# A change to a kernel

A Trainium2 kernel in Tile. Each change is traced through the code before it is run; then its result is given, and at the end why.

## The inputs

From the reference program:

~~~python
D_MODEL = 2048
BATCH = 1
SEQ = 512
DEPTH = 1
GRID_W = 64
MIX_DIM = D_MODEL
CONV_DIM = MIX_DIM // 2
NA_HEADS = 16
NA_HEAD_DIM = 64
NA_DIM = NA_HEADS * NA_HEAD_DIM
CONV_K = 31
WIN_H = 8
WIN_W = 16
IN_COLS = 2 * CONV_DIM + 3 * NA_DIM
D_FF = 5632
FFN_K = 3
EPS = 1e-6
kernel_name = "hybrid_conformer_conv_natten_convffn"
_drawn_inputs = setup_inputs
def setup_inputs(seed: int = 0) -> dict:
    key = jax.random.key(seed)
    ks = jax.random.split(key, 18)
    L = DEPTH
    def nrm(k, shape, scale):
        return jax.random.normal(k, shape, jnp.float32) * scale
    return {
        "x": nrm(ks[0], (BATCH, SEQ, D_MODEL), 1.0),
        "attn_norm_g": 1.0 + nrm(ks[1], (L, D_MODEL), 0.02),
        "w_in": nrm(ks[2], (L, D_MODEL, IN_COLS), D_MODEL ** -0.5),
        "conv_dw_w": nrm(ks[3], (L, CONV_K, CONV_DIM), CONV_K ** -0.5),
        "conv_dw_b": nrm(ks[4], (L, CONV_DIM), 0.02),
        "conv_ln_g": 1.0 + nrm(ks[5], (L, CONV_DIM), 0.02),
        "conv_ln_b": nrm(ks[6], (L, CONV_DIM), 0.02),
        "rpb": nrm(ks[7], (L, NA_HEADS, 2 * WIN_H - 1, 2 * WIN_W - 1), 0.1),
        "conv_out_g": 1.0 + nrm(ks[8], (L, CONV_DIM), 0.02),
        "na_out_g": 1.0 + nrm(ks[9], (L, NA_DIM), 0.02),
        "w_out": nrm(ks[10], (L, MIX_DIM, D_MODEL), MIX_DIM ** -0.5),
        "ffn_norm_g": 1.0 + nrm(ks[11], (L, D_MODEL), 0.02),
        "w_up": nrm(ks[12], (L, D_MODEL, 2 * D_FF), D_MODEL ** -0.5),
        "ffn_dw_w": nrm(ks[13], (L, FFN_K, 2 * D_FF), FFN_K ** -0.5),
        "ffn_dw_b": nrm(ks[14], (L, 2 * D_FF), 0.02),
        "w_down": nrm(ks[15], (L, D_FF, D_MODEL), D_FF ** -0.5),
        "final_norm_g": 1.0 + nrm(ks[16], (D_MODEL,), 0.02),
    }
def setup_inputs(seed=0):
    import zlib
    import numpy as np
    out = dict(_drawn_inputs(seed))
    spreads = {}
    factors = {'conv_dw_b': 2.711,
     'conv_ln_g': 4.234,
     'conv_ln_b': 4.912,
     'conv_out_g': 5.575,
     'na_out_g': 5.259,
     'ffn_norm_g': 5.03,
     'ffn_dw_b': 5.051,
     'final_norm_g': 2.902}
    for name, (base, spread) in spreads.items():
        noise = np.random.default_rng([zlib.crc32(name.encode()), seed]).standard_normal(out[name].shape)
        drawn = base * np.exp(spread * noise) if base else spread * noise
        out[name] = __import__('jax').numpy.asarray(drawn.astype(out[name].dtype))
    for name, factor in factors.items():
        out[name] = (out[name] * factor).astype(out[name].dtype)
    return out
~~~

## The kernel

This version passes the check below.

~~~python
from contextlib import ExitStack, contextmanager
import numpy as np
import concourse.bass as bass
import concourse.tile as tile
from concourse import mybir
from concourse.masks import make_identity
from concourse._compat import with_exitstack
F32 = mybir.dt.float32
F32R = mybir.dt.float32r
AF = mybir.ActivationFunctionType
ALU = mybir.AluOpType
AX = mybir.AxisListType
P = 128
D = 2048
S = 512
GW = 64
CONV = 1024
HEADS = 16
DH = 64
NA = 1024
CK = 31
WH = 8
WW = 16
FF = 5632
EPS = 1e-6
KD = D // P
NC_ = CONV // P
NP_ = HEADS // 2
NF = FF // P
U = 8
PAD = CK // 2
KW = 32
BLK = 16
NB = GW // BLK
KC0 = [0, 8, 24, 32]
H = S // 2
CH = 4
NCH = NF // CH
NT = 79
NR = 7
AHEAD = 3
STAT_AT = 1
IDLE = 9
NW = 4
NEG = -1.0e30
ORDER = "aaqaqaqaaqaqaqqq"
NORM_AT = 5
RA_AFTER = 5
PCOLS = [("g1", KD), ("dww", NC_ * CK), ("dwb", NC_), ("lng", NC_), ("lnb", NC_), ("cog", NC_),
         ("nag", NC_), ("g2", KD), ("fww", 2 * NF * 3), ("fwb", 2 * NF), ("g3", KD)]
POFF = {}
_o = 0
for _n, _w in PCOLS:
    POFF[_n] = _o
    _o += _w
NPAR = _o
@with_exitstack
def layer(ctx: ExitStack, tc: tile.TileContext, xT, w_in, w_out, w_up, w_down, par, tab, out):
    nc = tc.nc
    consts = ctx.enter_context(tc.tile_pool(name="consts", bufs=1))
    wpool = ctx.enter_context(tc.tile_pool(name="w", bufs=3))
    tp = ctx.enter_context(tc.tile_pool(name="t", bufs=NT))
    sm = ctx.enter_context(tc.tile_pool(name="sm", bufs=2))
    dram = ctx.enter_context(tc.tile_pool(name="dram", bufs=1, space=bass.MemoryType.DRAM))
    psm = ctx.enter_context(tc.tile_pool(name="psm", bufs=3, space=bass.MemoryType.PSUM))
    psa = ctx.enter_context(tc.tile_pool(name="psa", bufs=1, space=bass.MemoryType.PSUM))
    @contextmanager
    def shifted(by):
        at = tc.cur_priority
        tc.cur_priority = max(at + by, 0)
        yield
        tc.cur_priority = at + (tc.cur_priority - max(at + by, 0))
    def t2(name, dt=F32):
        return tp.tile([P, S], dt, tag="t2k", name=name)
    def t4(shape, name):
        return wpool.tile(shape, F32, tag="raw", name=name, bufs=NR)
    pin = tc.keep_in_program_order
    g1 = consts.tile([P, KD], F32, name="g1")
    pin(nc.scalar.dma_start(g1, par[:, POFF["g1"]:POFF["g1"] + KD]))
    prm = consts.tile([P, NPAR], F32, name="prm")
    def pc(name, i):
        o = POFF[name] + i
        return prm[:, o:o + 1]
    ones = consts.tile([P, P], F32, name="ones")
    nc.vector.memset(ones, 1.0)
    ident = consts.tile([P, P], F32, name="ident")
    make_identity(nc, ident)
    def raw_unit(src, n):
        raw = t4([P, U * P], "raw")
        return raw, nc.sync.dma_start(raw[:, :n], src)
    def parts(raw, n):
        hi = wpool.tile([P, U * P], F32R, tag="whi", name="whi", bufs=NW)
        lo = wpool.tile([P, U * P], F32R, tag="wlo", name="wlo", bufs=NW)
        i = nc.scalar.activation(hi[:, :n], raw[:, :n], AF.Copy)
        j = nc.vector.tensor_sub(lo[:, :n], raw[:, :n], hi[:, :n].bitcast(F32))
        return hi, lo, i, j
    def unit(src, n):
        return parts(raw_unit(src, n)[0], n)[:2]
    def mm3(ps, w, wk, mh, ml, start, stop):
        hi, lo = w[:2]
        a = slice(wk * P, (wk + 1) * P)
        nc.tensor.matmul(ps, hi[:, a], mh, start=start, stop=False)
        nc.tensor.matmul(ps, hi[:, a], ml, start=False, stop=False)
        return nc.tensor.matmul(ps, lo[:, a], mh, start=False, stop=stop)
    steps, asteps = [], []
    def tick(behind):
        for todo in (steps, asteps):
            while todo:
                try:
                    with tc.issue_after(behind.ins):
                        next(todo[0])
                    break
                except StopIteration:
                    todo.pop(0)
    plan, made = [], []
    def weights():
        at = weights.at
        weights.at += 1
        while len(made) < min(at + 1 + AHEAD, len(plan)):
            made.append(plan[len(made)]())
        return made[at]
    weights.at = 0
    def split(src, g, name):
        h, l = t2(name + "h", F32R), t2(name + "l", F32R)
        nc.scalar.activation(h, src, AF.Copy, scale=g)
        nc.vector.scalar_tensor_tensor(l, src, g, h.bitcast(F32), op0=ALU.mult, op1=ALU.subtract)
        return h, l
    def sum_sq(acc, src, first, to=slice(0, S)):
        if first:
            nc.scalar.activation(acc, src, AF.Square)
        else:
            q = t2("sq")[:, to]
            nc.scalar.activation(q, src, AF.Square)
            nc.vector.tensor_add(acc, acc, q)
    def rsqrt_steps(accs, n, name, to=slice(0, S), keep=True):
        if not isinstance(accs, tuple):
            accs = accs,
        m = (to.stop - to.start) // P
        ps = psa.tile([P, 2, S], F32, tag="sc", name="st")[:, 0]
        for i in range(m):
            for acc in accs:
                nc.tensor.matmul(ps[:, i:i + 1], acc[:, to.start + i * P:to.start + (i + 1) * P], ones[:, 0:1],
                                 start=acc is accs[0], stop=acc is accs[-1])
        v, r, y = (sm.tile([P, S // P], F32, tag="rs" + c, name="rs" + c)[:, :m] for c in "vry")
        nc.vector.tensor_scalar(v, ps[:, :m], 1.0 / n, EPS, op0=ALU.mult, op1=ALU.add)
        nc.scalar.activation(r, v, AF.Sqrt)
        nc.vector.reciprocal(r, r)
        nc.vector.scalar_tensor_tensor(y, r, -0.5, r, op0=ALU.mult, op1=ALU.mult)
        nc.vector.tensor_mul(y, y, v)
        nc.vector.scalar_tensor_tensor(y, y, 1.5, r, op0=ALU.add, op1=ALU.mult)
        dg = t2("dg")
        for i in range(m):
            nc.vector.tensor_scalar(dg[:, i * P:(i + 1) * P], ident, y[:, i:i + 1], None, op0=ALU.mult)
        yield
        ps = psa.tile([P, 2, S], F32, tag="sc", name="st")[:, 0]
        nc.tensor.matmul(ps[:, :m * P], ones, dg[:, :m * P], start=True, stop=True)
        if not keep:
            return ps[:, :m * P]
        res = t2(name)
        nc.scalar.activation(res[:, to], ps[:, :m * P], AF.Copy)
        return res
    def rsqrt_value(g):
        while True:
            try:
                next(g)
            except StopIteration as e:
                return e.value
    xs, x1 = [], []
    acc1 = t2("acc1")
    early = [[], []]
    def piece(u, j, c0, c1):
        if c0 == 0:
            early[j].append((t4([P, U * P], "raw"), wpool.tile([P, U * P], F32R, tag="whi", name="whi", bufs=NW),
                             wpool.tile([P, U * P], F32R, tag="wlo", name="wlo", bufs=NW)))
        n = (NC_, 0)[j]
        raw, hi, lo = (t[:, c0 * P:c1 * P] for t in early[j][u])
        pin(nc.sync.dma_start(raw, w_in[n, :, (u * U + c0) * P:(u * U + c1) * P]))
        pin(nc.scalar.activation(hi, raw, AF.Copy))
        pin(nc.vector.tensor_sub(lo, raw, hi.bitcast(F32)))
    idle = consts.tile([P, 1], F32, name="idle")
    pin(nc.scalar.activation(idle, ones[:, 0:1], AF.Square))
    ps = psa.tile([P, S], F32, tag="po", name="idle")
    for _ in range(IDLE):
        pin(nc.tensor.matmul(ps[:, :P], ones, ones, start=True, stop=True))
    pieces = {k: [(u, j, c0, c1) for j in range(2)]
              for k, u, c0, c1 in ((0, 0, 0, 2), (2, 0, 2, 4), (4, 0, 4, 8), (6, 1, 0, 4), (9, 1, 4, 8))}
    for k in range(KD):
        x1.append(t2("x"))
        last = pin(nc.sync.dma_start(x1[k], xT[k]))
        h, l = t2("xh", F32R), t2("xl", F32R)
        pin(nc.scalar.activation(h, x1[k], AF.Copy, scale=g1[:, k:k + 1]))
        pin(nc.vector.scalar_tensor_tensor(l, x1[k], g1[:, k:k + 1], h.bitcast(F32), op0=ALU.mult, op1=ALU.subtract))
        xs.append((h, l))
        for c in pieces.get(k, ()):
            piece(*c)
    with tc.issue_after(last.ins):
        nc.sync.dma_start(prm, par)
    a_, q_ = iter(range(NC_)), iter(range(NP_))
    for step in ORDER:
        i = next(a_ if step == "a" else q_)
        for n in ((NC_ + i, i) if step == "a" else (2 * NC_ + j * NP_ + i for j in range(3))):
            for u in range(KD // U):
                plan.append(lambda n=n, u=u: unit(w_in[n, :, u * U * P:(u + 1) * U * P], U * P))
    del plan[:4]
    for half in range(2):
        for d in range(KD):
            plan.append(lambda half=half, d=d: unit(w_out[half, d], U * P))
    rstd, late = [], []
    def stats1():
        for k in range(KD):
            sum_sq(acc1, x1[k], k == 0)
            if k % 4 == 3:
                yield
        for _ in range(STAT_AT):
            yield
        rstd.append((yield from rsqrt_steps(acc1, D, "rstd1")))
    steps.append(stats1())
    def project(n):
        ps = psm.tile([P, S], F32, tag="mm", name="pj")
        for u in range(KD // U):
            w = weights()
            for k in range(U):
                kk = u * U + k
                m = mm3(ps, w, k, xs[kk][0], xs[kk][1], kk == 0, kk == KD - 1)
            tick(m)
            while late and rstd:
                late.pop(0)()
        return ps
    def project_first():
        while len(made) < AHEAD:
            made.append(plan[len(made)]())
        both = [psa.tile([P, S], F32, tag="tr", name="pj", bufs=2) for _ in range(2)]
        for kk in range(KD):
            for j in range(2):
                m = mm3(both[j], early[j][kk // U][1:], kk % U, xs[kk][0], xs[kk][1], kk == 0, kk == KD - 1)
            if kk % 4 == 3:
                tick(m)
        return both
    ys, ypair = [], []
    def glu(i):
        pg, pv = project_first() if i == 0 else (project(NC_ + i), project(i))
        late.append(lambda: gated(i, pg, pv))
    def gated(i, pg, pv):
        g = t2("gate")
        nc.vector.tensor_mul(g, pg, rstd[0])
        nc.scalar.activation(g, g, AF.Sigmoid)
        nc.vector.tensor_mul(g, g, rstd[0])
        h = t2("ch")
        nc.vector.tensor_mul(h, pv, g)
        with shifted(600):
            if i % 2 == 0:
                ypair.append(t4([P, 2, S], "y"))
            y = ypair[-1][:, i % 2]
            o = POFF["dww"] + i * CK
            nc.vector.tensor_scalar(y, h, prm[:, o + PAD:o + PAD + 1], pc("dwb", i), op0=ALU.mult, op1=ALU.add)
            for j in range(CK):
                if j != PAD:
                    a, b = max(PAD - j, 0), S + min(PAD - j, 0)
                    nc.vector.scalar_tensor_tensor(y[:, a:b], h[:, a + j - PAD:b + j - PAD], prm[:, o + j:o + j + 1],
                                                   y[:, a:b], op0=ALU.mult, op1=ALU.add)
            ys.append(y)
    ma, ra = [], []
    def group_a():
        yield
        yield
        acc = t2("acc")
        nc.vector.tensor_add(acc, ys[0], ys[1])
        for i in range(2, NC_):
            nc.vector.tensor_add(acc, acc, ys[i])
        yield
        ps = psa.tile([P, 2, S], F32, tag="sc", name="st")[:, 0]
        nc.tensor.matmul(ps, ones, acc, start=True, stop=True)
        mu = t2("mu")
        nc.vector.tensor_scalar(mu, ps, 1.0 / CONV, None, op0=ALU.mult)
        acc = t2("acc")
        for i in range(NC_):
            nc.vector.tensor_sub(ys[i], ys[i], mu)
            sum_sq(acc, ys[i], i == 0)
        yield
        yield
        r = yield from rsqrt_steps(acc, CONV, "rln")
        acc = t2("acc")
        for i in range(NC_):
            nc.vector.tensor_mul(ys[i], ys[i], r)
            nc.scalar.activation(ys[i], ys[i], AF.Silu, scale=pc("lng", i), bias=pc("lnb", i))
            ma.append(split(ys[i], pc("cog", i), "ma"))
        for i in range(NC_):
            sum_sq(acc, ys[i], i == 0)
        for _ in range(RA_AFTER):
            yield
        ra.append((yield from rsqrt_steps(acc, CONV, "ra")))
    aos = []
    acc_na = t2("accna")
    def grid(t, c0, w):
        return t.rearrange("p (r c) -> p r c", c=GW)[:, :, c0:c0 + w]
    def qkv(p):
        got = []
        for j, nm in enumerate("qkv"):
            ps = project(2 * NC_ + j * NP_ + p)
            if nm == "q":
                t = t2(nm)
                by = "p (r b c) -> p r b c"
                nc.vector.tensor_mul(t.rearrange("p (b r c) -> p r b c", b=NB, r=WH),
                                     ps.rearrange(by, b=NB, r=WH), rstd[0].rearrange(by, b=NB, r=WH))
            elif nm == "k":
                t = t2(nm)
                nc.vector.tensor_mul(t, ps, rstd[0])
            else:
                t = [t2("vw").rearrange("p (b k) -> p b k", b=2) for _ in range(NB // 2)]
                for b in range(NB):
                    nc.vector.tensor_mul(t[b // 2][:, b % 2].rearrange("p (r c) -> p r c", c=KW), grid(ps, KC0[b], KW),
                                         grid(rstd[0], KC0[b], KW))
            got.append(t)
        return got
    def attend(p, q, k, v):
        hps = [slice(j * DH, (j + 1) * DH) for j in range(2)]
        vt = []
        for half in range(2):
            ps = psa.tile([P, 4, P], F32, tag="tr", name="trv", bufs=2)
            for c in range(4):
                nc.tensor.transpose(ps[:, c, :], v[half][:, c // 2, c % 2 * P:(c % 2 + 1) * P], ident)
            t = t2("vt").rearrange("p (c k) -> p c k", c=4)
            nc.scalar.activation(t, ps, AF.Copy)
            vt.append(t)
        po = psa.tile([P, S], F32, tag="po", name="po")
        soft = []
        def scores(b0):
            both = psa.tile([P, 2, 2, 2 * P], F32, tag="sc", name="sc")
            for i in range(2):
                b = b0 + i
                for j, hp in enumerate(hps):
                    m = nc.tensor.matmul(both[:, j, i, :], q[hp, b * P:(b + 1) * P], grid(k, KC0[b], KW)[hp],
                                         start=True, stop=True)
                    if i or j:
                        pin(m)
            for j in range(2):
                tb = t2("tab").rearrange("p (i k) -> p i k", i=2)
                i = nc.sync.dma_start(tb, tab[2 * p + j][:, b0 // 2:b0 // 2 + 2])
                if p == 0:
                    pin(i)
                s = t2("s").rearrange("p (i k) -> p i k", i=2)
                nc.vector.scalar_tensor_tensor(s, both[:, j], DH ** -0.5, tb, op0=ALU.mult, op1=ALU.add)
                nm = sm.tile([P, 2], F32, tag="nm", name="nm")
                nc.vector.tensor_reduce(nm, s, axis=AX.X, op=ALU.max, negate=True)
                su = sm.tile([P, 2], F32, tag="su", name="su")
                for i in range(2):
                    nc.scalar.activation(s[:, i], s[:, i], AF.Exp, bias=nm[:, i:i + 1], accum_out=su[:, i:i + 1])
                nc.vector.reciprocal(su, su)
                for i in range(2):
                    nc.scalar.activation(s[:, i], s[:, i], AF.Copy, scale=su[:, i:i + 1])
                soft.append(s)
        pts = []
        def turn():
            pts.clear()
            for j in range(2):
                s = soft.pop(0)
                ps = psa.tile([P, 4, P], F32, tag="tr", name="trp", bufs=2)
                for i in range(2):
                    for ch in range(2):
                        m = nc.tensor.transpose(ps[:, 2 * i + ch, :], s[:, i, ch * P:(ch + 1) * P], ident)
                        if i or j or ch:
                            pin(m)
                pt = t2("pt").rearrange("p (c k) -> p c k", c=4)
                nc.scalar.activation(pt, ps, AF.Copy)
                pts.append(pt)
        def values(b0):
            for i in range(2):
                b = b0 + i
                for ch in range(2):
                    for j in (1, 0):
                        hp = hps[j]
                        m = nc.tensor.matmul(grid(po, b * BLK, BLK)[hp], vt[b // 2][:, 2 * (b % 2) + ch, hp],
                                             pts[j][:, 2 * i + ch, :], start=(ch == 0), stop=(ch == 1))
                        if (i, ch, j) != (0, 0, 1):
                            pin(m)
        yield
        scores(0)
        yield
        yield
        if p < NORM_AT:
            turn()
            yield
            values(0)
            scores(2)
            yield
        else:
            scores(2)
            turn()
            yield
            values(0)
        yield
        turn()
        yield
        values(2)
        ao = t2("ao")
        nc.scalar.activation(ao, po, AF.Copy)
        aos.append(ao)
        sum_sq(acc_na, ao, p == 0)
        yield
    p, n = -1, 0
    for step in ORDER:
        if step == "a":
            if n < 2:
                with tc.issue_after(last.ins):
                    glu(n)
            else:
                glu(n)
            n += 1
            continue
        p += 1
        steps.append(attend(p, *qkv(p)))
        if p == NORM_AT:
            asteps.append(group_a())
    x2 = []
    for d in range(KD):
        xk = t2("x2")
        nc.sync.dma_start(xk, xT[d])
        x2.append(xk)
    def out_half(m, read):
        for d in range(KD):
            w = weights()
            ps = psm.tile([P, S], F32, tag="mm", name="po2")
            for k in range(U):
                i = mm3(ps, w, k, m[k][0], m[k][1], k == 0, k == U - 1)
            tick(i)
            read(d, ps)
    mb, wait = [], []
    def norm_b():
        r = yield from rsqrt_steps(acc_na, NA, "rna")
        for i in range(NP_):
            nc.vector.tensor_mul(aos[i], aos[i], r)
            mb.append(split(aos[i], pc("nag", i), "mb"))
            if i % 2:
                yield
    def read_a(d, ps):
        wait.append((d, ps))
        while ra and wait:
            d, ps = wait.pop(0)
            t = t2("oa")
            nc.vector.tensor_mul(t, ps, ra[0])
            nc.vector.tensor_add(x2[d], x2[d], t)
    steps.append(norm_b())
    assert len(ma) == NC_
    out_half(ma, read_a)
    assert not steps and not asteps and not wait
    sq2 = [dram.tile([P, S], F32, name=f"sq2{i}") for i in range(2)]
    xd = [dram.tile([P, S], F32, name=f"x2d{d}") for d in range(KD)]
    comb = [[] for _ in range(7)]
    def halves(src, c):
        t = t2("xc", F32R)
        nc.scalar.activation(t[:, :H], src, AF.Copy)
        nc.vector.tensor_sub(t[:, H:], src, t[:, :H].bitcast(F32))
        comb[c].append(t)
    def after(d, ps):
        nc.vector.tensor_add(x2[d], x2[d], ps)
        nc.sync.dma_start(xd[d], x2[d])
        q = t2("sq")
        nc.scalar.activation(q, x2[d], AF.Square)
        if d < 2:
            nc.gpsimd.dma_start(sq2[d], q)
        else:
            nc.gpsimd.dma_start(sq2[d % 2], q, accum_op=ALU.add)
        if d % 2 == 0:
            return
        b = []
        for i in (d - 1, d):
            t = t2("b")
            nc.scalar.activation(t, x2[i], AF.Copy, scale=pc("g2", i))
            b += [t[:, :H], t[:, H:]]
        b11, b12, b21, b22 = b
        t = t2("t")
        t1, t2_ = t[:, :H], t[:, H:]
        nc.vector.tensor_sub(t1, b11, b12)
        nc.vector.scalar_tensor_tensor(t2_, b22, -1.0, t1, op0=ALU.mult, op1=ALU.subtract)
        t = t2("t")
        t3, t4_ = t[:, :H], t[:, H:]
        nc.vector.tensor_sub(t3, b22, b12)
        nc.vector.scalar_tensor_tensor(t4_, t2_, -1.0, b21, op0=ALU.mult, op1=ALU.subtract)
        for c, f in enumerate((t4_, t1, t3, b11, t2_, b21, b22)):
            halves(f, c)
    rstd2 = []
    fwn = consts.tile([P, 3 * NF], F32, name="fwn")
    with tc.issue_after(last.ins):
        nc.vector.tensor_scalar(fwn, prm[:, POFF["fww"] + 3 * NF:POFF["fww"] + 6 * NF], -1.0, None, op0=ALU.mult)
    def stats2():
        acc2, q = t2("acc2"), t2("sq")
        nc.sync.dma_start(acc2, sq2[0])
        nc.sync.dma_start(q, sq2[1])
        yield
        nc.vector.tensor_add(acc2, acc2, q)
        rstd2.append((yield from rsqrt_steps(acc2, D, "rstd2")))
    def factors(f):
        def load(q):
            a[q] = raw_unit(w_up[f, q], U * P)[0]
            return a[q]
        def make(c):
            if c == 0:
                return load(A22)
            if c == 1:
                a["s"] = t4([P, U * P], "ws")
                add(a["s"], load(A21), a[A22])
            elif c == 2:
                add(a[A21], a[A21], load(A11))
                return a[A21]
            elif c == 3:
                return a[A11]
            elif c == 4:
                add(a["s"], a["s"], a[A11])
            elif c == 5:
                return load(A12)
            else:
                add(a["s"], a["s"], a[A12])
            return a["s"]
        a = {}
        return [lambda c=c: parts(make(c), U * P)[:2] for c in range(7)]
    A11, A21, A22, A12 = range(4)
    add = nc.vector.tensor_add
    def down_units(c, i, at):
        n = U // CH
        if not c:
            return ()
        if c < NCH - 1:
            return {3: (4 * i,), 6: (4 * i + n,)}.get(at, ())
        return {(1, 3): (0,), (1, 6): (2,), (2, 3): (4,), (2, 6): (6,), (3, 6): range(8, KD, n)}.get((i, at), ())
    def down_weights(f0, d0):
        return w_down[:, (f0 * KD + d0 * CH) * P:(f0 * KD + d0 * CH + U) * P]
    for c in range(NCH):
        for i in range(CH):
            for at, make in enumerate(factors(c * CH + i)):
                plan.append(make)
                for d0 in down_units(c, i, at):
                    plan.append(lambda c=c, d0=d0: unit(down_weights((c - 1) * CH, d0), U * P))
    out_half(mb, after)
    steps.append(stats2())
    def up(f, between):
        def product(c):
            w = weights()
            ps = (psa.tile([P, S], F32, tag="po", name="pu") if c == 6 else
                  psm.tile([P, S], F32, tag="mm", name="pu"))
            for k in range(U):
                hi, lo = (w[i][:, k * P:(k + 1) * P] for i in range(2))
                m = comb[c][k]
                wide = lambda: nc.tensor.matmul(ps, hi, m, start=k == 0, stop=k == U - 1)
                low = lambda: nc.tensor.matmul(ps[:, H:], lo, m[:, :H], start=False, stop=False)
                if k < U - 1:
                    wide()
                    i = low()
                else:
                    low()
                    i = wide()
            tick(i)
            between(c)
            return ps[:, :H], ps[:, H:]
        def copy(to, ps):
            nc.scalar.activation(to, ps, AF.Copy)
        def pair(name):
            return t2(name).rearrange("p (i t) -> p i t", i=2)
        def both(x):
            return x.unsqueeze(1).broadcast_to([P, 2, H])
        vv, low = pair("vv"), pair("pl")
        for i in range(2):
            m, l = product(i)
            copy(vv[:, i], m)
            copy(low[:, i], l)
        m7, l = product(2)
        add(vv, vv, low)
        low = pair("pl")
        copy(low[:, 0], l)
        m1, l = product(3)
        copy(low[:, 1], l)
        uu, v = pair("uu"), pair("vl")
        u, u2 = uu[:, 0], uu[:, 1]
        add(u2, m7, low[:, 0])
        add(v, vv, both(u2))
        m6, l = product(4)
        add(u, m1, low[:, 1])
        low = pair("pl")
        copy(low[:, 0], l)
        add(u2, u, m6)
        m2, l = product(5)
        add(u2, u2, low[:, 0])
        add(v, v, both(u2))
        add(vv[:, 1], vv[:, 1], u2)
        low, g = pair("pl"), pair("g")
        copy(low[:, 0], l)
        add(g[:, 0], u, m2)
        m3, l = product(6)
        copy(low[:, 1], l)
        add(g[:, 1], vv[:, 1], m3)
        add(g, g, low)
        g, v = (t.rearrange("p i t -> p (i t)") for t in (g, v))
        return g, v
    def up_apart(f, between):
        def product(c):
            w = weights()
            ps = (psa.tile([P, S], F32, tag="po", name="pu") if c == 6 else
                  psm.tile([P, S], F32, tag="mm", name="pu"))[:, :H]
            for k in range(U):
                m = comb[c][k]
                i = mm3(ps, w, k, m[:, :H], m[:, H:], k == 0, k == U - 1)
            tick(i)
            between(c)
            return ps
        vv, v, uu, g = (t2(n).rearrange("p (i t) -> p i t", i=2) for n in ("vv", "vl", "uu", "g"))
        both = lambda x: x.unsqueeze(1).broadcast_to([P, 2, H])
        for i in range(2):
            nc.scalar.activation(vv[:, i], product(i), AF.Copy)
        u, u2 = uu[:, 0], uu[:, 1]
        add(v, vv, both(product(2)))
        nc.scalar.activation(u, product(3), AF.Copy)
        add(u2, u, product(4))
        add(v, v, both(u2))
        add(vv[:, 1], vv[:, 1], u2)
        add(g[:, 0], u, product(5))
        add(g[:, 1], vv[:, 1], product(6))
        return tuple(t.rearrange("p i t -> p (i t)") for t in (g, v))
    def conv3(a, n):
        y = t2("uy")
        o = POFF["fww"] + 3 * n
        w, o = (prm, o) if n < NF else (fwn, o - POFF["fww"] - 3 * NF)
        nc.scalar.activation(y, a, AF.Identity, scale=w[:, o + 1:o + 2], bias=pc("fwb", n))
        nc.vector.scalar_tensor_tensor(y[:, 1:], a[:, :S - 1], w[:, o:o + 1], y[:, 1:], op0=ALU.mult, op1=ALU.add)
        nc.vector.scalar_tensor_tensor(y[:, :S - 1], a[:, 1:], w[:, o + 2:o + 3], y[:, :S - 1],
                                       op0=ALU.mult, op1=ALU.add)
        return y
    def hidden(f, between):
        g, v = (up_apart if f < CH else up)(f, between)
        nc.vector.tensor_mul(g, g, rstd2[0])
        nc.vector.tensor_mul(v, v, rstd2[0])
        g, v = conv3(g, f), conv3(v, NF + f)
        nc.scalar.activation(g, g, AF.Silu)
        nc.vector.tensor_mul(g, g, v)
        return g
    def in_two(g):
        h, l = t2("hh", F32R), t2("hl", F32R)
        nc.scalar.activation(h, g, AF.Copy)
        nc.vector.tensor_sub(l, g, h.bitcast(F32))
        return h, l
    def down(hs, ds, wide=False):
        for d0 in ds:
            w = weights()
            for d in range(d0, d0 + U // CH):
                ps = (psm.tile([P, S], F32, tag="mm", name="pd") if wide and d % 5 > 1 else
                      psa.tile([P, S], F32, tag="tr", name="pd", bufs=2))
                for k in range(CH):
                    mm3(ps, w, (d - d0) * CH + k, *hs[k], k == 0, k == CH - 1)
                t = t2("pdc")
                nc.scalar.activation(t, ps, AF.Copy)
                nc.gpsimd.dma_start(xd[d], t, accum_op=ALU.add)
    pend = None
    for c in range(NCH):
        hs = []
        for i in range(CH):
            last = c == NCH - 1 and i == CH - 1
            hs.append(hidden(c * CH + i, lambda at: None if last else down(pend, down_units(c, i, at))))
        hs = [in_two(h) for h in hs]
        if not last:
            pend = hs
    n = CH
    x2, ws = [], []
    def reload(d):
        x2.append(t2("x2"))
        nc.sync.dma_start(x2[d], xd[d])
    def last_weights(d0):
        raw, _ = raw_unit(down_weights(NF - CH, d0), U * P)
        for i in range(2):
            h, l = t2("dh", F32R), t2("dl", F32R)
            o = slice(i * n * P, (i + 1) * n * P)
            nc.scalar.activation(h, raw[:, o], AF.Copy)
            nc.vector.tensor_sub(l, raw[:, o], h.bitcast(F32))
            ws.append((h, l))
    for d in range(KD // 2):
        reload(d)
    for d in down_units(NCH - 1, CH - 1, 6):
        down(pend, (d,), wide=True)
        last_weights(len(ws))
        last_weights(len(ws))
    for d in range(KD // 2, KD):
        reload(d)
    def finish(d, r, to, apart=False):
        o = t2("fin").rearrange("p (i t) -> p i t", i=2)
        for i in range(2):
            x, g = x2[d + i][:, to], pc("g3", d + i)
            if apart:
                nc.scalar.activation(x, x, AF.Copy, scale=g)
                nc.gpsimd.tensor_mul(o[:, i], x, r)
            else:
                nc.vector.scalar_tensor_tensor(o[:, i], x, g, r, op0=ALU.mult, op1=ALU.mult)
        nc.sync.dma_start(out[d:d + 2, :, to].rearrange("d p t -> p d t"), o)
    def half(to, between):
        acc = t2("acc3")
        for d in range(KD):
            ps = psm.tile([P, S], F32, tag="mm", name="pd")[:, to]
            for k in range(n):
                mm3(ps, ws[d], k, hs[k][0][:, to], hs[k][1][:, to], k == 0, k == n - 1)
            nc.vector.tensor_add(x2[d][:, to], x2[d][:, to], ps)
            if d < KD - 1:
                sum_sq(acc[:, to], x2[d][:, to], d == 0, to=to)
            else:
                q = t2("sq")
                nc.scalar.activation(q[:, to], x2[d][:, to], AF.Square)
            between(d)
        return rsqrt_steps((acc, q), D, "rstd3", to=to, keep=False)
    h0, h1 = slice(0, H), slice(H, S)
    stats, todo = half(h0, lambda d: None), list(range(0, KD, 2))
    r0 = []
    def first_half(d):
        if d == 0:
            next(stats)
        elif d == 2:
            try:
                next(stats)
            except StopIteration as e:
                r0.append(e.value)
        elif d > 2 and d % 5 != 4 and todo:
            finish(todo.pop(0), r0[0], h0)
    r = rsqrt_value(half(h1, first_half))
    assert not todo
    rb = t2("rb")[:, h1]
    nc.scalar.activation(rb, r, AF.Copy)
    for d in range(0, KD, 2):
        apart = d in (2, 8)
        finish(d, rb if apart else r, h1, apart)
def _cols(a):
    return np.asarray(a).reshape(-1, P).T
def _units(w):
    k, n = w.shape
    return w.reshape(k // P, P, n // P, P).transpose(2, 1, 0, 3).reshape(n // P, P, k)
def kernel(**inputs):
    import concourse.bacc as bacc
    from concourse.bass_utils import run_bass_kernel_spmd
    a = {n: np.asarray(v) for n, v in inputs.items()}
    xT = np.ascontiguousarray(a["x"][0].T).reshape(KD, P, S)
    w_in = np.ascontiguousarray(_units(a["w_in"][0]))
    wo = a["w_out"][0]
    w_out = np.stack([_units(wo[:CONV]), _units(wo[CONV:])])
    w_up = _units(a["w_up"][0])
    wd = a["w_down"][0]
    w_down = np.concatenate([_units(wd[f * P:(f + CH) * P]).transpose(1, 0, 2).reshape(P, -1)
                             for f in range(0, NF, CH)], axis=1)
    wu = w_up.reshape(2, NF, P, KD // 2, 2, P).transpose(1, 0, 4, 2, 3, 5).reshape(NF, 4, P, U * P)
    w_up = np.ascontiguousarray(wu[:, [0, 2, 3, 1]])
    par = np.concatenate([
        _cols(a["attn_norm_g"][0]),
        a["conv_dw_w"][0].T.reshape(NC_, P, CK).transpose(1, 0, 2).reshape(P, -1),
        _cols(a["conv_dw_b"][0]), _cols(a["conv_ln_g"][0]), _cols(a["conv_ln_b"][0]),
        _cols(a["conv_out_g"][0]), _cols(a["na_out_g"][0]), _cols(a["ffn_norm_g"][0]),
        a["ffn_dw_w"][0].T.reshape(2 * NF, P, 3).transpose(1, 0, 2).reshape(P, -1),
        _cols(a["ffn_dw_b"][0]), _cols(a["final_norm_g"])], axis=1)
    rpb = a["rpb"][0]
    qr, qc = np.divmod(np.arange(P), BLK)
    kr, kc = np.divmod(np.arange(2 * P), KW)
    tab = np.full((HEADS, 3, P, 2 * P), NEG, rpb.dtype)
    for kind, b in ((0, 0), (1, 1), (2, 3)):
        c = b * BLK + qc[:, None]
        k = KC0[b] + kc[None, :]
        start = np.clip(c - WW // 2, 0, GW - WW)
        q_, k_ = np.nonzero((k >= start) & (k < start + WW))
        tab[:, kind, q_, k_] = rpb[:, kr[k_] - qr[q_] + WH - 1, (k - c)[q_, k_] + WW - 1]
    tab = np.ascontiguousarray(tab.transpose(0, 2, 1, 3))
    arrays = {"xT": xT, "w_in": w_in, "w_out": w_out, "w_up": w_up, "w_down": w_down,
              "par": np.ascontiguousarray(par), "tab": tab}
    nc = bacc.Bacc("TRN2", target_bir_lowering=False, num_devices=1, dynamic_dma_scratch_size=1024)
    args = [nc.dram_tensor(f"in_{n}", v.shape, mybir.dt.from_np(v.dtype), kind="ExternalInput").ap()
            for n, v in arrays.items()]
    out = nc.dram_tensor("out_T", (KD, P, S), F32, kind="ExternalOutput").ap()
    with tile.TileContext(nc) as tc:
        layer(tc, *args, out)
    r = run_bass_kernel_spmd(nc, [{f"in_{n}": v for n, v in arrays.items()}], core_ids=[0])
    return np.asarray(r.results[0]["out_T"]).reshape(D, S).T[None]
~~~

## The check

Each version is built for the chip and then run in the instruction-level simulator with its race detector on. The run must end, and the outputs must be finite and agree with the reference within bounds. A version can fail by a data race, a semaphore race, a deadlock, NaN or inf, wrong values, a read of memory that it has not written, or a refusal by the build. The simulator fills memory that was never written with NaN and refuses most reads of bytes that still belong to an earlier tile. Tile gives a tile its slot at its first write; tiles of one tag take their slots in the order in which the code first writes them, while other ready work may be reordered; a deadlock over slots is found when the kernel is built. The race detector takes semaphore waits and drains, with what follows from them, as order. Queue order serves between TensorE's matmuls and transposes, except in the row-tile case below; on another engine it does not order a compute instruction's write after an earlier compute instruction's read, whatever the distance. It also counts as data races, when nothing orders them, two engines on one PSUM bank and 32-partition quadrant, reads included; two matmuls from different row tiles of one tiling mode into one bank and quadrant; and two Pool instructions in which different Q7 cores both read or both write the same 16 partitions, the cores being counted from each operand's start partition. A wait on an engine's compute instruction covers its earlier compute instructions. Most reads of SBUF or PSUM bytes last written under another tensor's name are refused, padding included.

## Change 1, to the kernel above

~~~diff
--- before.py
+++ after.py
@@ -43,7 +43,7 @@
 IDLE = 9
 NW = 4
 NEG = -1.0e30
-ORDER = "aaqaqaqaaqaqaqqq"
+ORDER = "vvaaqaqaqaaqaqaqqq"
 NORM_AT = 5
 RA_AFTER = 5
 PCOLS = [("g1", KD), ("dww", NC_ * CK), ("dwb", NC_), ("lng", NC_), ("lnb", NC_), ("cog", NC_),
@@ -55,7 +55,7 @@
     _o += _w
 NPAR = _o
 @with_exitstack
-def layer(ctx: ExitStack, tc: tile.TileContext, xT, w_in, w_out, w_up, w_down, par, tab, out):
+def layer(ctx: ExitStack, tc: tile.TileContext, xT, w_in, w_v, w_out, w_up, w_down, par, tab, out):
     nc = tc.nc
     consts = ctx.enter_context(tc.tile_pool(name="consts", bufs=1))
     wpool = ctx.enter_context(tc.tile_pool(name="w", bufs=3))
@@ -132,11 +132,13 @@
             q = t2("sq")[:, to]
             nc.scalar.activation(q, src, AF.Square)
             nc.vector.tensor_add(acc, acc, q)
-    def rsqrt_steps(accs, n, name, to=slice(0, S), keep=True):
+    def rsqrt_steps(accs, n, name, to=slice(0, S), keep=True, col=None):
         if not isinstance(accs, tuple):
             accs = accs,
         m = (to.stop - to.start) // P
-        ps = psa.tile([P, 2, S], F32, tag="sc", name="st")[:, 0]
+        bank = lambda: (psa.tile([P, 2, S], F32, tag="sc", name="st")[:, 0] if col is None else
+                        psa.tile([P, S], F32, tag="po", name="st"))
+        ps = bank()
         for i in range(m):
             for acc in accs:
                 nc.tensor.matmul(ps[:, i:i + 1], acc[:, to.start + i * P:to.start + (i + 1) * P], ones[:, 0:1],
@@ -148,11 +150,13 @@
         nc.vector.scalar_tensor_tensor(y, r, -0.5, r, op0=ALU.mult, op1=ALU.mult)
         nc.vector.tensor_mul(y, y, v)
         nc.vector.scalar_tensor_tensor(y, y, 1.5, r, op0=ALU.add, op1=ALU.mult)
+        if col is not None:
+            nc.vector.tensor_copy(col, y)
         dg = t2("dg")
         for i in range(m):
             nc.vector.tensor_scalar(dg[:, i * P:(i + 1) * P], ident, y[:, i:i + 1], None, op0=ALU.mult)
         yield
-        ps = psa.tile([P, 2, S], F32, tag="sc", name="st")[:, 0]
+        ps = bank()
         nc.tensor.matmul(ps[:, :m * P], ones, dg[:, :m * P], start=True, stop=True)
         if not keep:
             return ps[:, :m * P]
@@ -165,16 +169,14 @@
                 next(g)
             except StopIteration as e:
                 return e.value
-    xs, x1 = [], []
+    xs, x1, early = [], [], []
     acc1 = t2("acc1")
-    early = [[], []]
-    def piece(u, j, c0, c1):
-        if c0 == 0:
-            early[j].append((t4([P, U * P], "raw"), wpool.tile([P, U * P], F32R, tag="whi", name="whi", bufs=NW),
-                             wpool.tile([P, U * P], F32R, tag="wlo", name="wlo", bufs=NW)))
-        n = (NC_, 0)[j]
-        raw, hi, lo = (t[:, c0 * P:c1 * P] for t in early[j][u])
-        pin(nc.sync.dma_start(raw, w_in[n, :, (u * U + c0) * P:(u * U + c1) * P]))
+    def piece(k):
+        if k % 2 == 0:
+            early.append((t4([P, U * P], "raw"), wpool.tile([P, U * P], F32R, tag="whi", name="whi", bufs=NW),
+                          wpool.tile([P, U * P], F32R, tag="wlo", name="wlo", bufs=NW)))
+        raw, hi, lo = (t[:, k % 2 * S:(k % 2 + 1) * S] for t in early[-1])
+        pin(nc.sync.dma_start(raw, w_v[0, k // 2, :, k % 2 * S:(k % 2 + 1) * S]))
         pin(nc.scalar.activation(hi, raw, AF.Copy))
         pin(nc.vector.tensor_sub(lo, raw, hi.bitcast(F32)))
     idle = consts.tile([P, 1], F32, name="idle")
@@ -182,8 +184,40 @@
     ps = psa.tile([P, S], F32, tag="po", name="idle")
     for _ in range(IDLE):
         pin(nc.tensor.matmul(ps[:, :P], ones, ones, start=True, stop=True))
-    pieces = {k: [(u, j, c0, c1) for j in range(2)]
-              for k, u, c0, c1 in ((0, 0, 0, 2), (2, 0, 2, 4), (4, 0, 4, 8), (6, 1, 0, 4), (9, 1, 4, 8))}
+    rcol = consts.tile([P, S // P], F32, name="rcol")
+    rstd, late = [], []
+    def stats1():
+        for k in range(KD):
+            sum_sq(acc1, x1[k], k == 0)
+            if k % 2:
+                yield
+        rstd.append((yield from rsqrt_steps(acc1, D, "rstd1", col=rcol)))
+    steps.append(stats1())
+    def value_sums(ps, w, kk, c):
+        a = slice(c * S, (c + 1) * S)
+        for i in range(S // P):
+            xh, xl = (x[:, i * P:(i + 1) * P] for x in xs[kk])
+            nc.tensor.matmul(ps[i], xh, w[0][:, a], start=kk == 0, stop=False)
+            nc.tensor.matmul(ps[i], xh, w[1][:, a], start=False, stop=False)
+            m = nc.tensor.matmul(ps[i], xl, w[0][:, a], start=False, stop=kk == KD - 1)
+        return m
+    vts = []
+    def value_tiles(ps):
+        vd = dram.tile([S, S], F32, name=f"vd{len(vts)}")
+        for i in range(S // P):
+            t = t2("v")
+            nc.scalar.activation(t, ps[i], AF.Copy, scale=rcol[:, i:i + 1])
+            nc.sync.dma_start(vd[i * P:(i + 1) * P], t)
+        by = vd.rearrange("(r c) d -> r c d", c=GW)
+        vt = []
+        for b in range(NB):
+            for ch in range(2):
+                vt.append(t2("vt"))
+                for r in range(4):
+                    nc.sync.dma_start(vt[-1][r * KW:(r + 1) * KW], by[4 * ch + r, KC0[b]:KC0[b] + KW])
+        vts.append(vt)
+    both = psa.tile([P, 2, S], F32, tag="sc", name="pv")
+    vps = [both[:, 0], both[:, 1]] + [psa.tile([P, S], F32, tag="tr", name="pv", bufs=2) for _ in range(2)]
     for k in range(KD):
         x1.append(t2("x"))
         last = pin(nc.sync.dma_start(x1[k], xT[k]))
@@ -191,30 +225,26 @@
         pin(nc.scalar.activation(h, x1[k], AF.Copy, scale=g1[:, k:k + 1]))
         pin(nc.vector.scalar_tensor_tensor(l, x1[k], g1[:, k:k + 1], h.bitcast(F32), op0=ALU.mult, op1=ALU.subtract))
         xs.append((h, l))
-        for c in pieces.get(k, ()):
-            piece(*c)
+        piece(k)
+        m = value_sums(vps, early[-1][1:], k, k % 2)
+        if k % 2:
+            tick(m)
+    late.append(lambda: value_tiles(vps))
     with tc.issue_after(last.ins):
         nc.sync.dma_start(prm, par)
     a_, q_ = iter(range(NC_)), iter(range(NP_))
-    for step in ORDER:
+    for step in ORDER[1:]:
+        if step == "v":
+            for u in range(KD // 2):
+                plan.append(lambda u=u: unit(w_v[1, u], U * P))
+            continue
         i = next(a_ if step == "a" else q_)
-        for n in ((NC_ + i, i) if step == "a" else (2 * NC_ + j * NP_ + i for j in range(3))):
+        for n in ((NC_ + i, i) if step == "a" else (2 * NC_ + j * NP_ + i for j in range(2))):
             for u in range(KD // U):
                 plan.append(lambda n=n, u=u: unit(w_in[n, :, u * U * P:(u + 1) * U * P], U * P))
-    del plan[:4]
     for half in range(2):
         for d in range(KD):
             plan.append(lambda half=half, d=d: unit(w_out[half, d], U * P))
-    rstd, late = [], []
-    def stats1():
-        for k in range(KD):
-            sum_sq(acc1, x1[k], k == 0)
-            if k % 4 == 3:
-                yield
-        for _ in range(STAT_AT):
-            yield
-        rstd.append((yield from rsqrt_steps(acc1, D, "rstd1")))
-    steps.append(stats1())
     def project(n):
         ps = psm.tile([P, S], F32, tag="mm", name="pj")
         for u in range(KD // U):
@@ -226,19 +256,19 @@
             while late and rstd:
                 late.pop(0)()
         return ps
-    def project_first():
-        while len(made) < AHEAD:
-            made.append(plan[len(made)]())
-        both = [psa.tile([P, S], F32, tag="tr", name="pj", bufs=2) for _ in range(2)]
-        for kk in range(KD):
-            for j in range(2):
-                m = mm3(both[j], early[j][kk // U][1:], kk % U, xs[kk][0], xs[kk][1], kk == 0, kk == KD - 1)
-            if kk % 4 == 3:
-                tick(m)
-        return both
+    def project_values():
+        while late:
+            late.pop(0)()
+        ps = ([psa.tile([P, S], F32, tag="tr", name="pv", bufs=2)] +
+              [psm.tile([P, S], F32, tag="mm", name="pv") for _ in range(3)])
+        for u in range(KD // 2):
+            w = weights()
+            for c in range(2):
+                value_sums(ps, w, 2 * u + c, c)
+        value_tiles(ps)
     ys, ypair = [], []
     def glu(i):
-        pg, pv = project_first() if i == 0 else (project(NC_ + i), project(i))
+        pg, pv = project(NC_ + i), project(i)
         late.append(lambda: gated(i, pg, pv))
     def gated(i, pg, pv):
         g = t2("gate")
@@ -295,33 +325,22 @@
         return t.rearrange("p (r c) -> p r c", c=GW)[:, :, c0:c0 + w]
     def qkv(p):
         got = []
-        for j, nm in enumerate("qkv"):
+        for j, nm in enumerate("qk"):
             ps = project(2 * NC_ + j * NP_ + p)
             if nm == "q":
                 t = t2(nm)
                 by = "p (r b c) -> p r b c"
                 nc.vector.tensor_mul(t.rearrange("p (b r c) -> p r b c", b=NB, r=WH),
                                      ps.rearrange(by, b=NB, r=WH), rstd[0].rearrange(by, b=NB, r=WH))
-            elif nm == "k":
+            else:
                 t = t2(nm)
                 nc.vector.tensor_mul(t, ps, rstd[0])
-            else:
-                t = [t2("vw").rearrange("p (b k) -> p b k", b=2) for _ in range(NB // 2)]
-                for b in range(NB):
-                    nc.vector.tensor_mul(t[b // 2][:, b % 2].rearrange("p (r c) -> p r c", c=KW), grid(ps, KC0[b], KW),
-                                         grid(rstd[0], KC0[b], KW))
             got.append(t)
         return got
-    def attend(p, q, k, v):
+    def attend(p, q, k):
         hps = [slice(j * DH, (j + 1) * DH) for j in range(2)]
-        vt = []
-        for half in range(2):
-            ps = psa.tile([P, 4, P], F32, tag="tr", name="trv", bufs=2)
-            for c in range(4):
-                nc.tensor.transpose(ps[:, c, :], v[half][:, c // 2, c % 2 * P:(c % 2 + 1) * P], ident)
-            t = t2("vt").rearrange("p (c k) -> p c k", c=4)
-            nc.scalar.activation(t, ps, AF.Copy)
-            vt.append(t)
+        vt = vts[p * 2 // NP_]
+        cols = [slice(p % (NP_ // 2) * P + j * DH, p % (NP_ // 2) * P + (j + 1) * DH) for j in range(2)]
         po = psa.tile([P, S], F32, tag="po", name="po")
         soft = []
         def scores(b0):
@@ -369,11 +388,10 @@
                 for ch in range(2):
                     for j in (1, 0):
                         hp = hps[j]
-                        m = nc.tensor.matmul(grid(po, b * BLK, BLK)[hp], vt[b // 2][:, 2 * (b % 2) + ch, hp],
+                        m = nc.tensor.matmul(grid(po, b * BLK, BLK)[hp], vt[2 * b + ch][:, cols[j]],
                                              pts[j][:, 2 * i + ch, :], start=(ch == 0), stop=(ch == 1))
                         if (i, ch, j) != (0, 0, 1):
                             pin(m)
-        yield
         scores(0)
         yield
         yield
@@ -396,9 +414,11 @@
         nc.scalar.activation(ao, po, AF.Copy)
         aos.append(ao)
         sum_sq(acc_na, ao, p == 0)
-        yield
     p, n = -1, 0
-    for step in ORDER:
+    for step in ORDER[1:]:
+        if step == "v":
+            project_values()
+            continue
         if step == "a":
             if n < 2:
                 with tc.issue_after(last.ins):
@@ -731,7 +751,9 @@
     from concourse.bass_utils import run_bass_kernel_spmd
     a = {n: np.asarray(v) for n, v in inputs.items()}
     xT = np.ascontiguousarray(a["x"][0].T).reshape(KD, P, S)
-    w_in = np.ascontiguousarray(_units(a["w_in"][0]))
+    w_in = np.ascontiguousarray(_units(a["w_in"][0][:, :2 * CONV + 2 * NA]))
+    wv = a["w_in"][0][:, 2 * CONV + 2 * NA:].reshape(KD // 2, 2, P, 2, S)
+    w_v = np.ascontiguousarray(wv.transpose(3, 0, 2, 1, 4).reshape(2, KD // 2, P, 2 * S))
     wo = a["w_out"][0]
     w_out = np.stack([_units(wo[:CONV]), _units(wo[CONV:])])
     w_up = _units(a["w_up"][0])
@@ -758,7 +780,7 @@
         q_, k_ = np.nonzero((k >= start) & (k < start + WW))
         tab[:, kind, q_, k_] = rpb[:, kr[k_] - qr[q_] + WH - 1, (k - c)[q_, k_] + WW - 1]
     tab = np.ascontiguousarray(tab.transpose(0, 2, 1, 3))
-    arrays = {"xT": xT, "w_in": w_in, "w_out": w_out, "w_up": w_up, "w_down": w_down,
+    arrays = {"xT": xT, "w_in": w_in, "w_v": w_v, "w_out": w_out, "w_up": w_up, "w_down": w_down,
               "par": np.ascontiguousarray(par), "tab": tab}
     nc = bacc.Bacc("TRN2", target_bir_lowering=False, num_devices=1, dynamic_dma_scratch_size=1024)
     args = [nc.dram_tensor(f"in_{n}", v.shape, mybir.dt.from_np(v.dtype), kind="ExternalInput").ap()
~~~

### Trace

1. Hunks in order.
 - `ORDER` gains a leading "vv", and `layer` gains `w_v`.
 - `rsqrt_steps` gains `col`. With it set, the statistics use the one-bank tag "po" instead of "sc", and `y` is copied to `col`.
 - `early` and `piece` now load `w_v[0]` in 512-column halves.
 - A new `rcol` tile of [128, 4] in `consts`. `stats1` moves up and yields every second k.
 - New `value_sums`, `vts`, `value_tiles`, and `vps` (the "sc" pair plus two "tr" banks). The x loop now issues the value matmuls and `tick`s.
 - `plan` takes eight `w_v[1]` units first. `del plan[:4]` goes.
 - `project_first` is replaced by `project_values`.
 - `qkv` loses v, and `attend` reads `vts`. Two yields go.
 - The host splits `w_in` and builds `w_v`.

2. PSUM space. Tag "mm" has 3 banks, "tr" 2, "po" 1 and "sc" 2 ([P, 2, S] fp32 is 4 KiB per partition). The sum is 8, the Trainium skill's limit per partition. Early on, `vps` holds "sc" and "tr", the idle matmuls hold "po", and the statistics with `col` also use "po". The sets are disjoint, so the statistics need not wait for `vps`.

3. Host layout. `wv` reshapes [2048, 1024] to [8, 2, 128, 2, 512]. The transpose (3, 0, 2, 1, 4) gives [column half, unit, P, row block in unit, 512], flattened to [2, 8, 128, 1024]. `piece(k)` reads `w_v[0, k // 2, :, k % 2 * S:...]`: for k = 0, unit 0, columns 0 to 511; for k = 7, unit 3, columns 512 to 1023; for k = 15, unit 7, the second half. Each is row block k, matching `xs[k]`.

4. Accumulation. In `value_sums`, `start=kk == 0` stands on the first matmul only, and the stop falls on the third at kk = 15. `ps[i]` is one full bank, 128 tokens by 512 columns, so no second group shares its bits. The operands are all F32R tiles in SBUF, and the output is fp32 PSUM of 512 columns, which is legal.

5. `early` slots. Each of 8 units takes a "whi" and a "wlo" slot with NW = 4. The k = 8 unit needs the k = 0, 1 unit's slot, whose readers are the value matmuls already issued in that loop. They wait on nothing later, so it frees.

6. Ticks against `stats1`. The generator body is `sum_sq(acc1, x1[k], k == 0)` then `if k % 2: yield`. The loop ticks at k = 1, 3, ..., 15: eight ticks.
 - Tick 1 sums x1[0] and x1[1] and stops at the yield of k = 1.
 - Tick 4, at loop k = 7, sums x1[6] and x1[7].
 - Tick 8, at loop k = 15, sums x1[14] and x1[15] and stops at the yield of k = 15.
 `x1` always has those entries. But `rsqrt_steps(acc1, D, "rstd1", col=rcol)` begins only on a ninth `next`.

7. Is there a ninth tick before `rcol` is read? After the loop come `late.append(lambda: value_tiles(vps))`, the `prm` load, the plan building and definitions. The step loop runs over `ORDER[1:]` = "vaaqaqaqaaqaqaqqq", so its first step is "v" and calls `project_values()`. Its opening lines are `while late: late.pop(0)()`. Unlike `project`, which has `while late and rstd:`, nothing tests `rstd`, and no tick stands in front.

8. So `value_tiles(vps)` is issued at once, and its first instruction is `nc.scalar.activation(t, ps[i], AF.Copy, scale=rcol[:, i:i + 1])`. The only writer of `rcol` is `nc.vector.tensor_copy(col, y)` inside `rsqrt_steps`, not yet traced. `rcol` is a fresh tile under its own name, with no memset. Dependencies follow traced order, so the later copy becomes a write after these reads, not their source. The scale operand is unwritten memory.

9. Does `project_values` make up for this later? Its loop calls `weights()` and `value_sums`, with no `tick`, and ends in a second `value_tiles(ps)`. That makes eight reads of `rcol` before any write. The ninth tick comes in `project(NC_ + 0)` of `glu(0)`, after both. The count rests on Python order alone, so every schedule has it.

10. `project_values` slots. One "tr" bank and three "mm" banks are taken. That "tr" allocation waits for the release of a `vps` bank, which needs the activation of step 8. The activation waits for no later instruction through the printed lines; how the builder treats a read of a tile without a slot is not shown.

11. The V gather. `vd` rows are tokens, and `by` is [8, 64, 512]. For b = 3, ch = 1, r = 3 the source is grid row 7, columns 32 to 63, into partitions 96 to 127, so partition r * 32 + c matches key index 128 * ch + 32 * r + c. `cols[j]` for p = 5, j = 1 is columns 192 to 255 of half 1, head 11. Correct.

12. Generator counts. `assert len(ma) == NC_` needs group_a's seventh `next`; `qkv(6)` and `qkv(7)` give four ticks each, eight in all. At `out_half(ma, ...)`, about two yields of attend 6, five of attend 7 and five of `norm_b` remain against 16 ticks, so the closing assert holds.

13. "t2k" pressure. Near the end: `xs` 32, the second half's `vt` 8 (the first half's are last read at p = 3), `ma` 16, `aos` up to 8, `rstd1` and `accna` 2. That is 66 of 79, leaving 13 for q, k, s, tab and pt. It is tight, and no cycle shows in the printed lines.

14. Weighing. The layout, banks and gather hold. The read of `rcol` in `value_tiles` before its first write is certain on every schedule and sits early in the kernel. The simulator fills such bytes with NaN, and a read of unwritten memory is its own failure, so that should be reported before any NaN in an output. A builder refusal or stall over the slotless tile is the lesser alternative. The forecast is a read of never-written memory.

Verdict before the run: it reads memory that it has not written, or goes out of bounds (chance of passing: 3 in 100).

### Result

The version deadlocked.

~~~text
DeadlockException: Deadlock detected!
Tile whi_4284 (needed by I-4286, InstActivation from kernel.py::94) is waiting for a slot of tag 'whi' (without tag= or offset=, a tile's tag is its name) of pool 'w' (bufs=4); all of that tag's slots are held by whi_4076, whi_4115, whi_4160, whi_4234.
Tile po2_4238 (needed by I-4239, InstMatmult from kernel.py::102) is waiting for a slot of tag 'mm' of pool 'psm' (bufs=3); all of that tag's slots are held by po2_4080, po2_4119, po2_4164.
Tile raw_4667 (needed by I-4668, InstDMACopy from kernel.py::90) is waiting for a slot of tag 'raw' (without tag= or offset=, a tile's tag is its name) of pool 'w' (bufs=7); all of that tag's slots are held by raw_4282, raw_4375, raw_4417, raw_4465, raw_4531, raw_4579, raw_4623.
If the tiles on a line above must be live at the same time, raise bufs= for their tag or give some of them another tag.
  line 789, in kernel: with tile.TileContext(nc) as tc:
~~~

## Trying a fix

All three "mm" banks hold po2 tiles, and a fourth, po2_4238, waits; the full whi and raw tags are likely its backlog. `read_a` holds each bank until `ra` exists. `group_a` fills `ra` on its next number 8 + `RA_AFTER` = 13. Dropping v from `qkv` cut the ticks of p = 6 and 7 from 12 to 8, so the 13th falls at d = 4, behind matmuls that need a fourth bank at d = 3. `ra` must come by d = 2; `RA_AFTER = 1` makes it the ninth next, d = 0 as before the change, with no extra bank. Steps 6 to 9 found another lost tick: `rcol` is read before it is written. Its two missing ticks must precede the queued `value_tiles(vps)`.

~~~diff
--- before.py
+++ after.py
@@ -46,5 +46,5 @@
 ORDER = "vvaaqaqaqaaqaqaqqq"
 NORM_AT = 5
-RA_AFTER = 5
+RA_AFTER = 1
 PCOLS = [("g1", KD), ("dww", NC_ * CK), ("dwb", NC_), ("lng", NC_), ("lnb", NC_), ("cog", NC_),
          ("nag", NC_), ("g2", KD), ("fww", 2 * NF * 3), ("fwb", 2 * NF), ("g3", KD)]
@@ -230,4 +230,6 @@
         if k % 2:
             tick(m)
+    while not rstd:
+        tick(m)
     late.append(lambda: value_tiles(vps))
     with tc.issue_after(last.ins):
~~~

`ra` exists when d = 0 is read, so one po2 bank at a time is released. The two added ticks write `rcol` and `rstd1` through the "po" bank while `vps` keeps "sc" and "tr"; the first attend is queued later, so its count is unchanged. `norm_b` still ends at d = 12. The risks are a tight "t2k" tag during the last projections and a fault of the simulated run that the build failure hid. A pass is likely. Chance of passing: 82 in 100.

The patched version passed the check.

The run confirms that both edits together remove the build's deadlock and that the simulated run passes; the patched version was not run on a chip. The patch cures the fault for the check. It keeps the whole change, but `RA_AFTER = 1` gives up four ticks of delay before the "ra" statistics; by the count, 2 or 3 would serve too. Neither edit was tested alone; that `RA_AFTER` is the one that removes the deadlock follows from the message and the count. "Its two missing ticks" is loose: the ninth writes `rcol`, the tenth fills `rstd`.

## Why change 1 failed

The deciding rule, from the code and the message: a slot frees only after all readers of its tile, so when no other slot of the tag can come free, those readers must not depend on work that is ordered behind a write waiting for a slot. Here `tc.issue_after(behind.ins)` in `tick` queues the matmuls that make `ra` behind the po2 matmuls of d = 3 and d = 4, which need banks that only the readers of `ra` release. Before the change twelve earlier calls let `ra` arrive at the first tick of `out_half`. The `rcol` read has its own rule: a read is ordered only after writes traced before it. No run showed that fault.

On a chip. The build stops while the instructions are being ordered, so no program exists and nothing reaches a chip.

The trace in hindsight. Step 12 stops too early. It counted "eight in all" correctly, but tested that only against `assert len(ma) == NC_` and the closing assert, as if `ra` could arrive at any time during `out_half`. Following the calls on through `RA_AFTER` to `ra.append` would have shown it; all of that is printed. Step 2 counted the three "mm" banks without asking when `read_a` frees them, and step 13 looked for a cycle only in "t2k".

Steps 6 to 9 recount correctly: `value_tiles` is traced before `tensor_copy(col, y)`. That read of unwritten memory was never run, because the build stopped first, so step 14 ranked it wrongly. Its statement that the banks hold is false too, for the "mm" banks run out. The patched version mends it along with the deadlock, so its pass does not show what that read alone would have done.

To carry over. When a change alters how many ticks drive a generator, or where they stand, recount its calls up to the value that delayed readers wait for, and compare the tiles written meanwhile with the tag's slots.
